# A change to a kernel

A Trainium2 kernel in Tile. Each change is traced through the code before it is run; then its result is given, and at the end why.

## The inputs

From the reference program:

~~~python
D_MODEL = 1024
BATCH = 1
SEQ = 512
DEPTH = 1
DEC_BATCH = 8
DEC_SEQ = 8
PAST_LEN = 2048
PAGE_SIZE = 128
HEAD_DIM = 64
FOX_HEADS = 8
FOX_KV_HEADS = 2
FOX_REP = FOX_HEADS // FOX_KV_HEADS
NSA_HEADS = 8
NSA_GROUPS = 2
NSA_REP = NSA_HEADS // NSA_GROUPS
CMP_STRIDE = 16
CMP_BLOCK = 2 * CMP_STRIDE
CMP_HIDDEN = 2 * HEAD_DIM
SEL_BLOCK = 64
N_SELECT = 16
WINDOW = 512
Q_BLOCK = 128
D_FF = 4 * D_MODEL
RMS_EPS = 1e-6
FORCE_BONUS = 1.0e4
FOX_QW = FOX_HEADS * HEAD_DIM
FOX_KVW = FOX_KV_HEADS * HEAD_DIM
NSA_QW = NSA_HEADS * HEAD_DIM
NSA_KVW = NSA_GROUPS * HEAD_DIM
IN_SPLITS = (FOX_QW, FOX_KVW, FOX_KVW, FOX_HEADS, NSA_QW, 6 * NSA_KVW, 3 * NSA_HEADS, 2 * D_MODEL)
IN_COLS = sum(IN_SPLITS)
IN_OFFSETS = tuple(int(o) for o in np.cumsum(IN_SPLITS)[:-1])
kernel_name = 'fox_nsa_gated_hybrid_step'
~~~

The reference program's inputs, by name, type and shape:

~~~text
x_prompt: float32 [1, 512, 1024]
x_sample: float32 [8, 8, 1024]
cache_fox_kv: float32 [1, 160, 128, 2, 2, 64]
cache_fox_logf: float32 [1, 160, 128, 8]
cache_nsa_kv: float32 [1, 160, 128, 4, 2, 64]
state_win_kv: float32 [1, 8, 512, 2, 2, 64]
page_table: int32 [8, 16]
c_prompt: float32 [1, 1024]
c_sample: float32 [8, 1024]
norm1_g: float32 [1, 1024]
norm2_g: float32 [1, 1024]
w_ada: float32 [1, 1024, 6144]
b_ada: float32 [1, 6144]
w_in: float32 [1, 1024, 4128]
b_fox_f: float32 [1, 8]
fox_qn_g: float32 [1, 64]
fox_kn_g: float32 [1, 64]
nsa_qn_g: float32 [1, 64]
nsa_kn_cmp_g: float32 [1, 64]
nsa_kn_slc_g: float32 [1, 64]
nsa_kn_win_g: float32 [1, 64]
cmp_pos_k: float32 [1, 32, 64]
cmp_w1_k: float32 [1, 2048, 128]
cmp_w2_k: float32 [1, 128, 64]
cmp_pos_v: float32 [1, 32, 64]
cmp_w1_v: float32 [1, 2048, 128]
cmp_w2_v: float32 [1, 128, 64]
w_br_fox: float32 [1, 512, 1024]
w_br_nsa: float32 [1, 512, 1024]
w_out: float32 [1, 1024, 1024]
w_up: float32 [1, 1024, 4096]
w_down: float32 [1, 4096, 1024]
~~~

## The kernel

This version passes the check below. Parts that the changes do not touch are left out, as marked.

~~~python
from contextlib import ExitStack, nullcontext
import concourse.bass as bass
import concourse.tile as tile
from concourse import mybir
F32 = mybir.dt.float32
F32R = mybir.dt.float32r
BF16 = mybir.dt.bfloat16
I32 = mybir.dt.int32
AF = mybir.ActivationFunctionType
OP = mybir.AluOpType
AX = mybir.AxisListType
P = 128
D = 1024
NK = D // P
SEQ = 512
NB = 8
NS = 64
NT = SEQ + NS
HALF = NT // 2
TOK = 2080
# ... lines 21 to 27 left out
TILES = [(0, 128), (128, 128), (256, 128), (384, 128), (512, 64)]
def dram(ap, offset, pattern):
    return bass.AP(tensor=ap.tensor, offset=ap.offset + offset, ap=pattern)
def three(a, b):
    return ((a[0], b[0]), (a[1], b[0]), (a[0], b[1]))
class Step:
# ... lines 34 to 39 stand in the diff
        self.keep = self.pool("keep", self.top)
        self.ps = self.top.enter_context(tc.tile_pool(name="ps", bufs=1, space=bass.MemoryType.PSUM))
        self.small = self.pool("small", self.top, bufs=2)
    def pool(self, name, ctx, bufs=1, **kw):
        return ctx.enter_context(self.tc.tile_pool(name=name, bufs=bufs, reuse_waits="tile", **kw))
    def bank(self, tag, bufs, name):
        return self.ps.tile([P, 512], F32, tag=tag, bufs=bufs, name=name)
    def trb(self, name):
        return self.bank("tr", 2, name)
    def mmb(self, name):
        return self.bank("mm", 4, name)
# ... lines 51 to 60 stand in the diff
        if op1 is None:
            self.nc.vector.tensor_scalar(out, a, s1, s2, op0=op0, **kw)
        else:
            self.nc.vector.tensor_scalar(out, a, s1, s2, op0=op0, op1=op1, **kw)
    def stt(self, out, a, s, b, op0, op1):
        self.nc.vector.scalar_tensor_tensor(out, a, s, b, op0=op0, op1=op1)
    def act(self, out, in_, f=AF.Copy, **kw):
        self.nc.scalar.activation(out, in_, f, **kw)
    def cp(self, out, in_):
        self.nc.vector.tensor_copy(out, in_)
# ... lines 71 to 76 left out
    def iota(self, out, pattern, base=0, mult=0):
        self.nc.gpsimd.iota(out, pattern=pattern, base=base, channel_multiplier=mult,
                            allow_small_or_imprecise_dtypes=True)
    def split(self, h, l, x, eng=None):
        self.act(h, x)
        (eng or self.nc.vector).tensor_tensor(l, x, h.bitcast(F32), op=OP.subtract)
# ... lines 83 to 98 left out
    def gather(self, out, rows, idx):
        self.nc.gpsimd.indirect_dma_start(out=out, out_offset=None, in_=rows,
                                          in_offset=bass.IndirectOffsetOnAxis(ap=idx, axis=0))
    def by_page(self, b, pieces):
        nc = self.nc
        for p in range(16):
            with self.tc.issue_after(self.paged[-16]) if len(self.paged) >= 16 else nullcontext():
                n = nc.sync.value_load(self.ptp[0:1, 16 * b + p:16 * b + p + 1], min_val=0, max_val=NPHYS - 1)
                page = self.I["cache_nsa_kv"][0, bass.ds(n, 1)].rearrange("o (q c) e g d -> (o q) c (e g d)", q=8)
                for t, cs, es in pieces:
                    ins = nc.sync.dma_start(t[8 * p:8 * p + 8], page[:, cs, es])
                self.paged.append(ins.ins)
    def stream(self, pool, src, shape, tag, uid, raws=2, bufs=2, parts=2):
        nc = self.nc
        wh = pool.tile(shape, F32R, tag=tag + "h", bufs=bufs, name=f"{tag}h{uid}")
        wl = pool.tile(shape, F32R, tag=tag + "l", bufs=bufs, name=f"{tag}l{uid}")
        n = shape[1] // parts
        for i in range(parts):
            s = slice(n * i, n * i + n)
            raw = pool.tile([P, n] + shape[2:], F32, tag=tag + "r", bufs=raws, name=f"{tag}r{uid}_{i}")
            for sl, a in src(s):
                nc.sync.dma_start(raw[sl], a)
            self.split(wh[:, s], wl[:, s], raw)
        return wh, wl
    @staticmethod
# ... lines 124 to 182 stand in the diff
        field("p31", [(OP.bitwise_and, 31)])
        field("g_row", [(OP.bitwise_and, 63), (OP.arith_shift_right, 5)])
        h_row = field("h_row", [(OP.bitwise_and, 63), (OP.arith_shift_right, 3)])
        sl = c("slope_i", [P, 1], I32)
# ... lines 187 to 219 stand in the diff
        nc.scalar.dma_start(c("bfox", [P, 8]), dram(I["b_fox_f"], 0, [[0, P], [1, 8]]))
# ... lines 221 to 229 stand in the diff
        nc.vector.memset(self.cT, 0.0)
        bc = self.trb("bc")
        for k in range(NK):
            self.tr(bc[:, 16 * k:16 * k + 9], c9t[:, P * k:P * k + P])
        self.ts(self.cT[:, :, 0:9], bc[:, 0:128].rearrange("p (k r) -> p k r", r=16)[:, :, 0:9], 0.5, None, OP.mult)
    def ada_load(self, ch, w):
        self.nc.sync.dma_start(w, self.I["w_ada"][0, :, 256 * ch:256 * ch + 256].rearrange("(k p) e -> p k e", p=P))
    def ada(self, ch, w, part, s):
        nc, cT, modT = self.nc, self.cT, self.modT
        pb = self.mmb(f"ada{ch}")
        for k in range(NK):
            j = k % 4
            self.mm(pb[32 * j:32 * j + 32, 0:256], cT[:, k, :], w[:, k, :], k < 4, k >= 4)
        self.copy(part, pb[:, 0:256])
        tb = self.trb(f"adat{ch}")
        for j in range(2):
            self.tr(tb[:, P * j:P * j + P], part[:, P * j:P * j + P])
# ... lines 247 to 257 stand in the diff
            e = ch % 2
            w = a[:, 2048 * e:2048 * e + 2048].rearrange("p (k c) -> p k c", k=NK)
            self.ada_load(ch, w)
# ... lines 261 to 297 stand in the diff
                for i in range(4):
# ... lines 299 to 305 stand in the diff
            self.tr(tb[:, P * kv:P * kv + P], part[:, P * kv:P * kv + P])
        self.nc.vector.tensor_reduce(self.cmpb, tb[:, 0:256].rearrange("p (k i r) -> p k r i", k=2, i=4)[:, :, 0, :],
                                     axis=AX.X, op=OP.add)
    def silu2(self, pool, hb, W, bias, tag, uid):
        xb = pool.tile([P, W], F32, tag=tag + "x", name=f"{tag}x{uid}")
        self.act(xb, hb, AF.Identity, bias=bias)
        th = pool.tile([P, W], F32, tag=tag + "t", bufs=2, name=f"{tag}t{uid}")
        self.act(th, xb, AF.Tanh, scale=0.5)
        self.stt(th, th, 1.0, xb, OP.add, OP.mult)
        return th
    def rms_cols(self, pool, ob, n, G, tag, uid):
        ov = ob[:n, 0:64 * G].rearrange("p (g d) -> p g d", d=64)
        sq = pool.tile([P, G, 64], F32, tag=tag + "q", name=f"{tag}q{uid}")
        self.act(sq[:n], ov, AF.Square)
        ss = self.small.tile([P, G], F32, tag=tag + "s", name=f"{tag}s{uid}")
        self.nc.vector.tensor_reduce(ss[:n], sq[:n], axis=AX.X, op=OP.add)
        rs = self.small.tile([P, G], F32, tag=tag + "r", name=f"{tag}r{uid}")
        self.rsqrt(rs[:n], ss[:n], 1.0 / 64)
# ... lines 324 to 386 stand in the diff
            cur, nxt = sc[i % 2], sc[(i + 1) % 2]
            self.tt(fl(nxt, 0, 16 - sh), fl(cur, 0, 16 - sh), fl(cur, sh, 16), OP.add)
            self.cp(fl(nxt, 16 - sh, 16), fl(cur, 16 - sh, 16))
        cur = sc[0]
        tot = pa.tile([P, NB, 8], F32, name="tot")
        self.cp(tot, cur[:, :, 0, :])
        xb = self.mmb("xsuf")
        self.mm(xb[:, 0:64], triS, tot.rearrange("p b h -> p (b h)"), True, True)
# ... lines 395 to 404 stand in the diff
        for h in range(2):
            tb = self.trb(f"nt{n}_{i}{h}")
# ... lines 407 to 419 stand in the diff
            self.tt(s, s, coef[:, k, 1:9, None].to_broadcast([P, NB, 8]), OP.mult)
            self.tt(s, s, shift[:, k, 1:9, None].to_broadcast([P, NB, 8]), OP.add)
    def split_rows(self, hf, hH, hL):
        for k in range(NK):
            self.split(hH[:, k], hL[:, k], hf[:, k])
    def split_pack(self, h2, x, eng=None):
        self.act(h2[:, 0:NT], x)
        for o, n, i in ((NT + NS, SEQ, 0), (NT, NS, SEQ)):
            (eng or self.nc.vector).tensor_tensor(h2[:, o:o + n], x[:, i:i + n], h2[:, i:i + n].bitcast(F32),
                                                  op=OP.subtract)
# ... lines 430 to 432 left out
    def rows_mm(self, pb, i, n, terms, c0=0):
        if i < 4:
            h, l = slice(P * i, P * i + P), slice(NT + NS + P * i, NT + NS + P * i + P)
            todo = [(a[:, s], w) for a, (wh, wl) in terms for s, w in ((h, wh), (l, wh), (h, wl))]
        else:
            todo = [(a[:, SEQ:SEQ + P], w) for a, ws in terms for w in ws]
        for c, (a, w) in enumerate(todo):
            self.mm(pb[:, 0:n], a, w, c == 0, c == len(todo) - 1)
    def zc(self, c0, n):
# ... lines 442 to 452 stand in the diff
                o = TOK + 2208 + 264 * (ci % 2)
                self.fold(self.zv(i, c0, n), pb[:, 0:n], self.r1[:NS, o:o + n])
    def head_norm(self, pz, uid, c0, nh, gain=None):
        nc = self.nc
        ss = self.small.tile([P, 5, nh], F32, tag=f"hss{nh}", name=f"hss{uid}")
        rs = self.small.tile([P, 5, nh], F32, tag=f"hrs{nh}", name=f"hrs{uid}")
        nc.vector.memset(ss[64:128, 4, :], 1.0)
        for i, (t0, m) in enumerate(TILES):
            if pz is None:
                sq = self.r1[:, TOK + 1056 + 512 * (i % 2):TOK + 1056 + 512 * (i % 2) + 64 * nh].rearrange(
                    "p (h d) -> p h d", d=64)
            else:
                sq = pz.tile([P, nh, 64], F32, tag="zsq", bufs=2, name=f"zsq{uid}{i}")
# ... lines 466 to 492 left out
        lf = lf3.rearrange("p i h -> p (i h)")
# ... lines 494 to 510 left out
    def sample_q(self, bd, c0, gi):
        self.nc.vector.memset(bd, 0.0)
        tb = self.trb(f"sq{gi}")
        for p in range(4):
            self.tr(tb[:, NS * p:NS * p + NS], self.zS[:, c0 + P * p:c0 + P * p + P])
        for g in range(2):
            for r in range(4):
                e, q = r % 2, 2 * g + r // 2
                self.act(bd[64 * g:64 * g + 64, :, g, r, :],
                         tb[64 * e:64 * e + 64, NS * q:NS * q + NS].rearrange("p (b t) -> p b t", t=8),
                         scale=self.gcol[64 * e:64 * e + 64, gi:gi + 1])
    def sample_kv(self):
        tb = self.trb("skn")
# ... lines 524 to 533 left out
        for kv in range(2):
# ... lines 535 to 544 left out
    def cmp_prompt_b(self, pk, pc):
        hb = self.mmb("phid")
        for jj in range(4):
            ws = []
            for n_ in "kv":
                w1 = pk.tile([P, 4, P], F32, tag="w1", bufs=4, name=f"pw1{n_}{jj}")
                self.nc.sync.dma_start(w1, self.I[f"cmp_w1_{n_}"][0, 512 * jj:512 * jj + 512].rearrange(
                    "(j p) h -> p j h", p=P))
                ws.append(w1)
            for i in range(4):
                n = 4 * jj + i
                for kv in range(2):
                    self.mm(hb[64 * kv:64 * kv + 64, 0:P], self.pxT[kv][:, n % 8, n // 8:n // 8 + 64], ws[kv][:, i, :],
                            n == 0, n == 15)
        self.phs = self.r1[:, TOK + 2080:TOK + 2208]
        self.copy(self.phs, hb[:, 0:P])
# ... lines 561 to 573 stand in the diff
    def cmp_prompt_e(self, pc):
        tb = self.trb("pkct")
        self.tr(tb[:, 0:32], self.pkn[:32].rearrange("p g d -> p (g d)"))
        kt = pc.tile([P, 32], F32, name="pkt")
        self.act(kt, tb[:, 0:32], scale=self.gcol[:, 2:3])
        for g in range(2):
            lo = slice(64 * g, 64 * g + 64)
            hi = slice(64 - 64 * g, 128 - 64 * g)
# ... lines 582 to 590 left out
    def prompt_attention(self, pk, pn, pp):
# ... lines 592 to 594 left out
        self.iota(cpos, [[16, 32]], base=31)
# ... lines 596 to 607 left out
        for br, r in [(br, r) for r in range(4) for br in ("slc", "win")] + [("fox", r) for r in range(4)]:
# ... lines 609 to 623 left out
            E = [None, None]
# ... lines 625 to 638 left out
                self.oT = self.keep.tile([P, 8, NT], F32, tag="r1", bufs=1, name="oT")
# ... lines 640 to 654 left out
    def kstack(self, pp, br, c0, tag="kst"):
        tb = self.trb(f"kt{br}")
# ... lines 657 to 670 left out
    def qstack(self, pp, which, c0, gi, rp, early=False):
# ... lines 672 to 697 left out
    def scores(self, pp, br, r, g, q, kst, row):
# ... lines 699 to 701 left out
        E = pp.tile([P, 1280], F32, tag="S", bufs=4, name=f"S{u}")
# ... lines 703 to 726 left out
        for ks in ((0,), (1,), (2, 3)):
# ... lines 728 to 746 left out
        ob = self.ob
# ... lines 748 to 780 left out
        tb = self.trb(f"ct{r}")
# ... lines 782 to 800 left out
        self.iota(cpos, [[16, 127]], base=31 - 2048)
        rc = s1.tile([P, 127], F32, name="rc")
        self.ts(rc, cpos, slope, None, OP.mult)
        pb = self.mmb("csc")
# ... lines 805 to 808 left out
        pc = s1.tile([P, 4, P], F32, name="pc")
# ... lines 810 to 819 left out
        tb = self.trb("cpt")
# ... lines 821 to 831 left out
        pb = self.mmb("imp")
# ... lines 833 to 864 left out
        pb = self.mmb("selx")
# ... lines 866 to 875 left out
        pb = self.mmb("gts")
# ... lines 877 to 888 left out
        pb = self.mmb("cumn")
# ... lines 890 to 892 left out
        tb = self.trb("ncnt")
# ... lines 894 to 939 left out
        self.iota(ramp, [[4, 4], [1, 4], [16, P]], base=-2048)
# ... lines 941 to 959 left out
        for hf in range(2):
# ... lines 961 to 972 left out
        nc, small = self.nc, self.small
# ... lines 974 to 1015 left out
        tb = self.trb(f"wk{b}")
# ... lines 1017 to 1020 left out
        pb = self.mmb(f"sn{b}")
# ... lines 1022 to 1027 left out
        pb = self.mmb(f"sw{b}")
# ... lines 1029 to 1053 left out
        ob = self.so
# ... lines 1055 to 1066 left out
        tb = self.trb(f"spw{b}")
# ... lines 1068 to 1087 left out
        nc, I = self.nc, self.I
# ... lines 1089 to 1131 left out
        for hf in range(2):
# ... lines 1133 to 1142 left out
        nc, I = self.nc, self.I
# ... lines 1144 to 1160 left out
    def mlp(self, pf, hH, hL, x2, acc):
        nc, I, O = self.nc, self.I, self.O
# ... lines 1163 to 1183 left out
        for blk in range(NBLK):
            us = up(blk)
            wd = []
            for q in range(2):
                v = I["w_down"][0, 512 * blk + 256 * q:512 * blk + 256 * q + 256, :].rearrange("(k p) c -> p k c", p=P)
                w = self.stream(pf, lambda s, v=v: [((slice(None),), v[:, s])], [P, 2, D], "wd", f"{blk}{q}",
                                raws=3, bufs=2)
                wd += [(w[0][:, k], w[1][:, k]) for k in range(2)]
            for i, (t0, m) in enumerate(TILES):
                for hf in range(2):
                    cs = slice(512 * hf, 512 * hf + 512)
# ... lines 1195 to 1209 left out
    def run(self):
        nc, I, O, keep = self.nc, self.I, self.O, self.keep
        self.modT = keep.tile([P, 48, 9], F32, name="modT")
        self.gate = keep.tile([P, 5, 24], F32, name="gate")
        self.logf = keep.tile([P, 5, 8], F32, name="logf")
        octx = ExitStack()
        op = self.pool("op", octx)
        self.kcT = op.tile([P, NB, P], F32, name="kcT")
        self.vc = op.tile([P, NB, P], F32, name="vc")
        self.Dt = op.tile([P, NB, 16, 8], F32, name="Dt")
        self.bdF = op.tile([P, NB, 2, 4, 8], F32, name="bdF")
        self.bdN = op.tile([P, NB, 2, 4, 8], F32, name="bdN")
        self.knT = op.tile([P, 3, NS], F32, name="knT")
# ... lines 1223 to 1265 stand in the diff
        self.r1 = keep.tile([P, 5 * D], F32, tag="r1", bufs=1, name="r1w")
        self.zS = self.r1[:NS, 0:TOK]
# ... lines 1268 to 1280 stand in the diff
            self.ada_later()
            self.cmp_prompt_a(pk, pc)
            self.project(pw, 2, 1816, 264, h2)
            self.ada_later()
            self.head_norm(None, "sk", C_SK, 2, 1)
            self.cmp_prompt_b(pk, pc)
            self.project(pw, 3, 512, 264, h2)
# ... lines 1288 to 1307 left out
            self.kslc = self.kstack(pk, "slc", C_SK, "w1")
            self.qnsa = self.qstack(pk, "nsa", C_NQ, 1, 0, early=True)
            self.project(pw, 7, 256, 256, h2)
            self.ada_later()
        with ExitStack() as c:
            pn = self.pool("pn", c)
            pp = self.pp = self.pool("pp", c)
            self.prompt_attention(pk, pn, pp)
        kctx.close()
# ... lines 1317 to 1323 stand in the diff
                self.sample_prepare(sq, s1)
            sp = self.pool("sp", c)
            self.sample_attention(sp)
        octx.close()
        mctx = ExitStack()
        pm = self.pool("pm", mctx)
        mix2 = pm.tile([P, NK, 2 * NT], F32R, name="mix2")
        with ExitStack() as c:
            pq = self.pool("pq", c)
            hH = pq.tile([P, NK, NT], F32R, name="hH2")
# ... lines 1334 to 1336 left out
        x2 = keep.tile([P, 5, D], F32, tag="r1", bufs=1, name="x2")
        hf = keep.tile([P, NK, NT], F32, tag="r2", bufs=1, name="hf2")
# ... lines 1339 to 1352 left out
    def x_rows(self, i):
        t0, m = TILES[i]
        return self.I["x_prompt"][0, t0:t0 + m] if i < 4 else self.I["x_sample"].rearrange("b t d -> (b t) d")
# ... lines 1356 to 1369 left out
def kernel(**inputs):
# ... lines 1371 to 1374 left out
    arrays, I, O = {}, {}, {}
    for name in INS:
        a = np.ascontiguousarray(inputs[name])
        arrays[f"in_{name}"] = a
        I[name] = nc.dram_tensor(f"in_{name}", a.shape, mybir.dt.from_np(a.dtype), kind="ExternalInput").ap()
    for name, shape in OUTS:
        O[name] = nc.dram_tensor(f"out_{name}", shape, F32, kind="ExternalOutput").ap()
# ... lines 1382 to 1385 left out
~~~

## The check

Each version is built for the chip and then run in the instruction-level simulator with its race detector on. The run must end, and the outputs must be finite and agree with the reference within bounds. A version can fail by a data race, a semaphore race, a deadlock, NaN or inf, wrong values, a read of memory that it has not written, or a refusal by the build. The simulator fills memory that was never written with NaN and refuses most reads of bytes that still belong to an earlier tile. Tile gives a tile its slot at its first write; tiles of one tag take their slots in the order in which the code first writes them, while other ready work may be reordered; a deadlock over slots is found when the kernel is built.

## Change 1, to the kernel above

~~~diff
--- before.py
+++ after.py
@@ -34,6 +34,7 @@
     def __init__(self, tc, I, O):
         self.tc, self.nc, self.I, self.O = tc, tc.nc, I, O
         self.turn = 0
+        self.chain = None
         self.paged = []
         self.top = ExitStack()
         self.const = self.pool("const", self.top)
@@ -51,10 +52,16 @@
     def accb(self, name):
         return self.bank("acc", 2, name)
     def mm(self, out, a, b, start, stop):
-        self.nc.tensor.matmul(out, a, b, start=start, stop=stop, skip_group_check=True)
+        self.link(self.nc.tensor.matmul(out, a, b, start=start, stop=stop, skip_group_check=True))
     def tr(self, out, in_):
         n = in_.shape[0]
-        self.nc.tensor.transpose(out, in_, self.identF[:n, :n])
+        self.link(self.nc.tensor.transpose(out, in_, self.identF[:n, :n]))
+    def link(self, ins):
+        if self.chain:
+            self.tc.add_manual_dep(ins.ins, self.chain, mybir.DependencyInfo(
+                mybir.DependencyClass.NoSync, mybir.DependencyReason.DATA), reason="order")
+        if self.chain is not None:
+            self.chain = ins.ins.name
     def tt(self, out, a, b, op):
         self.nc.vector.tensor_tensor(out, a, b, op=op)
     def ts(self, out, a, s1, s2, op0, op1=None, **kw):
@@ -124,59 +131,74 @@
     def cols(w, c0, n):
         v = w[0, :, c0:c0 + n].rearrange("(k p) c -> p k c", p=P)
         return lambda s: [((slice(None),), v[:, s])]
-    def constants(self, pa, pd):
-        nc, I, const, small = self.nc, self.I, self.const, self.small
-        ts, cp = self.ts, self.cp
-        def c(name, shape, dt=F32):
-            t = const.tile(shape, dt, name=name)
-            setattr(self, name, t)
-            return t
-        pt = c("pt", [P, NB], I32)
-        ptr = pa.tile([16, NB], I32, name="ptr")
+    def const_tile(self, name, shape, dt=F32):
+        t = self.const.tile(shape, dt, name=name)
+        setattr(self, name, t)
+        return t
+    def field(self, name, ops):
+        t = self.const.tile([P, 1], I32, name=name + "_i")
+        src = self.pidx
+        for op, v in ops:
+            self.ts(t, src, v, None, op)
+            src = t
+        self.cp(self.const_tile(name, [P, 1]), src)
+        return t
+    def page_rows(self, pe):
+        nc, I, ts, cp, c = self.nc, self.I, self.ts, self.cp, self.const_tile
+        ptr = pe.tile([16, NB], I32, name="ptr")
         nc.sync.dma_start(ptr, dram(I["page_table"], 0, [[1, 16], [16, NB]]))
-        self.c9 = pd.tile([9, D], F32, tag="ro", bufs=4, name="c9")
-        nc.sync.dma_start(self.c9[0:1], I["c_prompt"])
-        nc.sync.dma_start(self.c9[1:9], I["c_sample"])
-        self.cmp_raw(pa)
         nc.sync.dma_start(c("ptp", [1, P], I32), I["page_table"].rearrange("b n -> (b n)")[None, :])
-        pidx = c("pidx", [P, 1], I32)
-        nc.gpsimd.iota(pidx, pattern=[[0, 1]], base=0, channel_multiplier=1)
-        pgi = pa.tile([16, P], I32, name="pgi")
+        pgi = pe.tile([16, P], I32, name="pgi")
         nc.gpsimd.iota(pgi, pattern=[[1, 16], [0, 8]], base=0, channel_multiplier=-1)
-        pgs = pa.tile([16, P], F32, name="pgs")
+        nc.gpsimd.iota(c("pidx", [P, 1], I32), pattern=[[0, 1]], base=0, channel_multiplier=1)
+        nc.gpsimd.iota(c("jp", [P, P], I32), pattern=[[1, P]], base=0, channel_multiplier=-1)
+        pgs = pe.tile([16, P], F32, name="pgs")
         ts(pgs, pgi, 0.0, None, OP.is_equal)
-        ptf = pa.tile([16, NB], F32, name="ptf")
+        self.field("t_row", [(OP.bitwise_and, 7)])
+        ptf = pe.tile([16, NB], F32, name="ptf")
         cp(ptf, ptr)
         b0 = self.trb("b0")
         self.mm(b0[:, 0:NB], pgs, ptf, True, True)
-        cp(pt, b0[:, 0:NB])
-        jp = c("jp", [P, P], I32)
-        nc.gpsimd.iota(jp, pattern=[[1, P]], base=0, channel_multiplier=-1)
-        def field(name, ops):
-            t = const.tile([P, 1], I32, name=name + "_i")
-            src = pidx
-            for op, v in ops:
-                ts(t, src, v, None, op)
-                src = t
-            f = c(name, [P, 1])
-            cp(f, src)
-            return t
-        field("t_row", [(OP.bitwise_and, 7)])
+        cp(c("pt", [P, NB], I32), b0[:, 0:NB])
         self.ck_idx = c("ck_idx", [P, NB], I32)
-        ts(self.ck_idx, pt, 8.0, self.t_row, OP.mult, OP.add)
+        ts(self.ck_idx, self.pt, 8.0, self.t_row, OP.mult, OP.add)
         self.tok_idx = c("tok_idx", [P, 2, 16, NB], I32)
-        for h in range(2):
-            for j in range(16):
-                ts(self.tok_idx[:, h, j, :], self.ck_idx, 32.0, float(2 * j + h), OP.mult, OP.add)
+        for j in range(16):
+            ts(self.tok_idx[:, 0, j, :], self.ck_idx, 32.0, float(2 * j), OP.mult, OP.add)
+        ts(c("identF", [P, P]), self.jp, 0.0, None, OP.is_equal)
+        self.nsa_rows = I["cache_nsa_kv"].rearrange("o n t (h e) g d -> (o n t h) (e g d)", h=2)
+        self.fox_rows = I["cache_fox_kv"].rearrange("o n (q t) e g d -> (o n q) (t e g d)", q=32)
+        self.lf_rows = I["cache_fox_logf"].rearrange("o n (q t) h -> (o n q) (t h)", q=8)
+    def constants(self):
+        nc, I, ts, cp, c = self.nc, self.I, self.ts, self.cp, self.const_tile
+        gains = c("gains", [8, P])
+        pos = c("pos", [32, P])
+        chan = c("chan", [64, P])
+        for i, n in enumerate("kv"):
+            nc.scalar.dma_start(pos[16 * i:16 * i + 16], I[f"cmp_pos_{n}"].rearrange("o (j c) d -> (o j) (c d)", c=2))
+        nc.scalar.dma_start(chan[0:48], I["b_ada"].rearrange("o (j p) -> (o j) p", p=P))
+        nc.scalar.dma_start(chan[48:56], I["norm1_g"].rearrange("o (j p) -> (o j) p", p=P))
+        nc.scalar.dma_start(chan[56:64], I["norm2_g"].rearrange("o (j p) -> (o j) p", p=P))
+        for i, n in enumerate(["fox_qn_g", "nsa_qn_g", "nsa_kn_cmp_g"]):
+            nc.scalar.dma_start(gains[i:i + 1].rearrange("o (a d) -> o a d", a=2),
+                                dram(I[n], 0, [[64, 1], [0, 2], [1, 64]]))
+        b1 = self.trb("b1")
+        self.tr(b1[:, 72:104], pos)
+        self.tr(b1[:, 8:72], chan)
+        self.tr(b1[:, 0:3], gains[0:3])
+        cp(c("posT", [P, 32]), b1[:, 72:104])
+        cp(c("chT", [P, 64]), b1[:, 8:72])
+        gcol = c("gcol", [P, 3])
+        ts(gcol[:, 0:2], b1[:, 0:2], 0.125, None, OP.mult)
+        cp(gcol[:, 2:3], b1[:, 2:3])
+    def late_constants(self):
+        nc, I, ts, c, jp, field = self.nc, self.I, self.ts, self.const_tile, self.jp, self.field
+        for j in range(16):
+            ts(self.tok_idx[:, 1, j, :], self.ck_idx, 32.0, float(2 * j + 1), OP.mult, OP.add)
         self.q_idx = c("q_idx", [P, 4, NB], I32)
         for h in range(4):
             ts(self.q_idx[:, h, :], self.ck_idx, 4.0, float(h), OP.mult, OP.add)
-        self.nsa_rows = I["cache_nsa_kv"].rearrange("o n t (h e) g d -> (o n t h) (e g d)", h=2)
-        self.fox_rows = I["cache_fox_kv"].rearrange("o n (q t) e g d -> (o n q) (t e g d)", q=32)
-        self.lf_rows = I["cache_fox_logf"].rearrange("o n (q t) h -> (o n q) (t h)", q=8)
-        ts(c("identF", [P, P]), jp, 0.0, None, OP.is_equal)
-        ones = c("ones", [P, P])
-        nc.vector.memset(ones, 1.0)
+        nc.vector.memset(c("ones", [P, P]), 1.0)
         field("prow", [])
         field("p_hi", [(OP.arith_shift_right, 3)])
         field("p63", [(OP.bitwise_and, 63)])
@@ -187,33 +209,6 @@
         ts(sl, h_row, -1.0, 126.0, OP.mult, OP.add)
         ts(sl, sl, 23, None, OP.logical_shift_left)
         self.slope = sl.bitcast(F32)
-        gains = c("gains", [8, P])
-        for i, n in enumerate(["fox_qn_g", "nsa_qn_g", "nsa_kn_cmp_g"]):
-            nc.scalar.dma_start(gains[i:i + 1].rearrange("o (a d) -> o a d", a=2),
-                              dram(I[n], 0, [[64, 1], [0, 2], [1, 64]]))
-        pos = c("pos", [32, P])
-        for i, n in enumerate("kv"):
-            nc.scalar.dma_start(pos[16 * i:16 * i + 16], I[f"cmp_pos_{n}"].rearrange("o (j c) d -> (o j) (c d)", c=2))
-        chan = c("chan", [64, P])
-        nc.scalar.dma_start(chan[0:48], I["b_ada"].rearrange("o (j p) -> (o j) p", p=P))
-        nc.scalar.dma_start(chan[48:56], I["norm1_g"].rearrange("o (j p) -> (o j) p", p=P))
-        nc.scalar.dma_start(chan[56:64], I["norm2_g"].rearrange("o (j p) -> (o j) p", p=P))
-        b1 = self.trb("b1")
-        self.tr(b1[:, 0:3], gains[0:3])
-        self.tr(b1[:, 8:72], chan)
-        self.tr(b1[:, 72:104], pos)
-        gcol = c("gcol", [P, 3])
-        ts(gcol[:, 0:2], b1[:, 0:2], 0.125, None, OP.mult)
-        cp(gcol[:, 2:3], b1[:, 2:3])
-        cp(c("chT", [P, 64]), b1[:, 8:72])
-        cp(c("posT", [P, 32]), b1[:, 72:104])
-    def late_constants(self):
-        nc, I, ts = self.nc, self.I, self.ts
-        const, jp = self.const, self.jp
-        def c(name, shape, dt=F32):
-            t = const.tile(shape, dt, name=name)
-            setattr(self, name, t)
-            return t
         kgain = c("kgain", [P, 3, 64])
         for i, n in enumerate(["fox_kn_g", "nsa_kn_slc_g", "nsa_kn_win_g"]):
             nc.scalar.dma_start(kgain[:, i, :], dram(I[n], 0, [[0, P], [1, 64]]))
@@ -221,9 +216,12 @@
         ts(c("identB", [P, P], BF16), jp, 0.0, None, OP.is_equal)
         ts(c("diagB", [P, P], BF16), jp, 0.0, NEG, OP.is_gt, OP.mult)
         ts(c("triU", [P, P]), jp, 0.0, None, OP.is_ge)
-    def ada_start(self, pa):
-        nc, c9 = self.nc, self.c9
-        c9t = pa.tile([9, D], F32, tag="ro", bufs=4, name="c9t")
+    def ada_start(self, pl):
+        nc = self.nc
+        c9 = pl.tile([9, D], F32, tag="ro", bufs=4, name="c9")
+        nc.sync.dma_start(c9[0:1], self.I["c_prompt"])
+        nc.sync.dma_start(c9[1:9], self.I["c_sample"])
+        c9t = pl.tile([9, D], F32, tag="ro", bufs=4, name="c9t")
         self.act(c9t, c9, AF.Tanh, scale=0.5)
         self.stt(c9t, c9t, 1.0, c9, OP.add, OP.mult)
         self.cT = self.adw[:, 4736:4992].rearrange("p (k r) -> p k r", k=NK)
@@ -247,11 +245,12 @@
         nc.vector.tensor_reduce(s, tb[:, 0:256].rearrange("p (j g r) -> p j r g", j=2, g=4)[:, :, 0:9, :],
                                 axis=AX.X, op=OP.add)
         self.tt(modT[:, 2 * ch:2 * ch + 2, :], s, self.chT[:, 2 * ch:2 * ch + 2, None].to_broadcast([P, 2, 9]), OP.add)
-    def ada_first(self, pa, ch):
-        w = pa.tile([P, NK, 256], F32, tag="wada", bufs=2, name=f"wada{ch}")
+    def ada_first_load(self, pe, ch):
+        w = self.adas[ch] = pe.tile([P, NK, 256], F32, tag="big", bufs=3, name=f"wada{ch}")
         self.ada_load(ch, w)
-        self.ada(ch, w, pa.tile([P, 256], F32, tag="adap", bufs=2, name=f"adap{ch}"),
-                 pa.tile([P, 2, 9], F32, tag="adas", bufs=2, name=f"adas{ch}"))
+    def ada_first(self, pe, ch):
+        self.ada(ch, self.adas[ch], pe.tile([P, 256], F32, tag="adap", bufs=2, name=f"adap{ch}"),
+                 pe.tile([P, 2, 9], F32, tag="adas", bufs=2, name=f"adas{ch}"))
     def ada_later(self, n=1):
         a = self.adw
         for ch in range(self.adn, min(self.adn + n, 24)):
@@ -261,37 +260,37 @@
             self.ada(ch, w, a[:, 4096 + 256 * e:4352 + 256 * e],
                      a[:, 4608 + 18 * e:4626 + 18 * e].rearrange("p (j r) -> p j r", j=2))
         self.adn = min(self.adn + n, 24)
-    def cmp_raw(self, pa):
-        self.w1raw = []
+    def cmp_raw(self, pe, kv):
+        n = "kv"[kv]
+        raw = pe.tile([P, 16, P], F32, tag="big", bufs=3, name=f"w1raw{n}")
+        self.nc.sync.dma_start(raw, self.I[f"cmp_w1_{n}"][0].rearrange("(j p) h -> p j h", p=P))
+        self.w1raw.append(raw)
+    def cmp_weights(self, pl):
+        r1 = self.keep.tile([P, 5 * D], F32R, tag="r1", bufs=1, name="w1hlk")
+        w1 = [r1[:, 0:4 * D].rearrange("p (e j h) -> p e j h", e=2, j=16),
+              pl.tile([P, 2, 16, P], F32R, name="w1hlv")]
+        self.cmpw = [(w[:, 0], w[:, 1]) for w in w1]
+        for i in (0, 2, 1, 3):
+            for kv in range(2):
+                s = slice(4 * i, 4 * i + 4)
+                self.split(w1[kv][:, 0, s], w1[kv][:, 1, s], self.w1raw[kv][:, s])
+        self.ring = []
+        for i in range(3):
+            xh = pl.tile([P, 514], F32R, name=f"xh{i}") if i else r1[:, 4 * D:4 * D + 514]
+            xl = pl.tile([P, 514], F32R, name=f"xl{i}")
+            self.nc.vector.memset(xh[:, 512:514].bitcast(F32), 0.0)
+            self.nc.vector.memset(xl[:, 512:514].bitcast(F32), 0.0)
+            self.ring.append((xh, xl))
+    def cmp_second(self):
+        self.w2 = []
         for n in "kv":
-            raw = pa.tile([P, 16, P], F32, tag="big", bufs=2, name=f"w1raw{n}")
-            self.nc.sync.dma_start(raw, self.I[f"cmp_w1_{n}"][0].rearrange("(j p) h -> p j h", p=P))
-            self.w1raw.append(raw)
-    def cmp_weights(self, pa, pb):
-        nc, I = self.nc, self.I
-        self.cmpw = []
-        self.cmpb = self.keep.tile([P, 2], F32, name="cmpb")
-        for kv, n in enumerate("kv"):
-            raw = self.w1raw[kv]
-            w1 = (self.keep.tile([P, 2, 16, P], F32R, tag="r1", bufs=1, name="w1hlk") if kv == 0
-                  else pa.tile([P, 2, 16, P], F32R, name="w1hlv"))
-            for i in range(4):
-                s = slice(4 * i, 4 * i + 4)
-                self.split(w1[:, 0, s], w1[:, 1, s], raw[:, s])
             w2 = self.keep.tile([P, 64], F32, name=f"w2{n}")
             w2r = self.keep.tile([P, 64], F32, name=f"w2raw{n}")
-            nc.scalar.dma_start(w2r, I[f"cmp_w2_{n}"][0])
+            self.nc.scalar.dma_start(w2r, self.I[f"cmp_w2_{n}"][0])
             self.ts(w2, w2r, 0.5, None, OP.mult)
-            self.cmpw.append((w1[:, 0], w1[:, 1], w2, self.cmpb[:, kv:kv + 1]))
-        self.ring = []
-        for i in range(4):
-            xh = pa.tile([P, 514], F32R, name=f"xh{i}")
-            xl = pa.tile([P, 514], F32R, name=f"xl{i}")
-            nc.vector.memset(xh[:, 512:514].bitcast(F32), 0.0)
-            nc.vector.memset(xl[:, 512:514].bitcast(F32), 0.0)
-            self.ring.append((xh, xl))
-        self.ringn = 0
-    def cmp_bias(self, pa):
+            self.w2.append(w2)
+    def cmp_bias(self, pe):
+        self.cmpb = self.keep.tile([P, 2], F32, name="cmpb")
         pb = self.mmb("posb")
         for kv in range(2):
             for j in range(4):
@@ -299,7 +298,7 @@
                     n = 16 * kv + 4 * j + i
                     self.mm(pb[32 * i:32 * i + 32, P * kv:P * kv + P], self.posT[:, n:n + 1].to_broadcast([P, 32]),
                             self.w1raw[kv][:, 4 * j + i, :], j == 0, j == 3)
-        part = pa.tile([P, 256], F32, tag="adap", bufs=2, name="posp")
+        part = pe.tile([P, 256], F32, tag="adap", bufs=2, name="posp")
         self.act(part, pb[:, 0:256])
         tb = self.trb("posbt")
         for kv in range(2):
@@ -324,63 +323,135 @@
         kn = pool.tile([P, G, 64], F32, tag=tag + "n", name=f"{tag}n{uid}")
         self.tt(kn[:n], ov, rs[:n, :, None].to_broadcast([n, G, 64]), OP.mult)
         return kn
-    def cmp_load(self, pa, b, q):
-        if b in (5, 7):
-            if q % 2 == 0:
-                self.pg = pa.tile([P, 8, 256], F32, tag="cpg", bufs=2, name=f"cpg{b}_{q}")
-                self.by_page(b, [(self.pg, slice(4 * q, 4 * q + 8), slice(0, 256))])
-            r = self.pg[:, 4 * (q % 2):4 * (q % 2) + 4]
-        else:
-            r = pa.tile([P, 4, 256], F32, tag="craw", bufs=6, name=f"craw{b}_{q}")
+    BY_PAGE = (2, 3, 6)
+    def cmp_pages(self, pe, b):
+        self.cpg[b] = pe.tile([P, 16, 256], F32, tag="cpg", bufs=2, name=f"cpg{b}")
+        self.by_page(b, [(self.cpg[b], slice(0, 16), slice(0, 256))])
+    def cmp_load(self, pe, n):
+        i, q = n // 4, n % 4
+        rs = []
+        for b in (2 * i, 2 * i + 1):
+            if b in self.BY_PAGE:
+                rs.append(self.cpg[b][:, 4 * q:4 * q + 4])
+                continue
+            r = pe.tile([P, 4, 256], F32, tag="craw", bufs=4, name=f"craw{b}_{q}")
             for c in range(4):
                 self.gather(r[:, c, :], self.nsa_rows, self.tok_idx[:, 0, 4 * q + c, b:b + 1])
-        o = pa.tile([P, 2, 2, 4, 64], F32, tag="ro", bufs=4, name=f"ro{b}_{q}")
-        self.cp(o.rearrange("p e g c d -> p c e g d"), r.rearrange("p c (e g d) -> p c e g d", e=2, g=2))
-        return o
-    def cmp_start(self, pa, i):
-        self.hid = [(self.mmb if i % 2 else self.accb)(f"hid{i}{kv}") for kv in range(2)]
-    def cmp_step(self, pa, i, j):
-        if j % 2 == 0:
-            self.ros = [self.cmp_load(pa, b, j // 2) for b in (2 * i, 2 * i + 1)]
+            rs.append(r)
+        self.raws[n] = rs
+    def cmp_order(self, pl, n):
+        self.ros[n] = []
+        for e, r in enumerate(self.raws.pop(n)):
+            o = pl.tile([P, 2, 2, 4, 64], F32, tag="ro", bufs=4, name=f"ro{n}_{e}")
+            self.cp(o.rearrange("p e g c d -> p c e g d"), r.rearrange("p c (e g d) -> p c e g d", e=2, g=2))
+            self.ros[n].append(o)
+    def rows_turn(self, u):
+        n, j, kv = u // 4, (u // 2) % 8, u % 2
+        xh, xl = self.ring[u % 3]
+        tb = self.trb(f"ct{u}")
+        for s in range(2):
+            for g in range(2):
+                self.tr(tb[:, P * (2 * s + g):P * (2 * s + g) + P],
+                        self.ros[n][s][:, kv, g, 2 * (j % 2):2 * (j % 2) + 2, :].rearrange("p c d -> p (c d)"))
+        self.split(xh[:, 0:512], xl[:, 0:512], tb)
+    def cmp_hidden(self, u):
+        i, j, kv = u // 16, (u // 2) % 8, u % 2
+        if u % 16 == 0:
+            self.hid[i] = [(self.accb if i % 2 else self.mmb)(f"hid{i}{e}") for e in range(2)]
+        wh, wl = self.cmpw[kv]
+        n = 6 * j
+        for w, x in three((wh, wl), self.ring[u % 3]):
+            for half in range(2):
+                self.mm(self.hid[i][kv], w[:, 8 * half + j, :], x[:, half:half + 512], n == 0, n == 47)
+                n += 1
+    def cmp_act(self, pl, i):
+        self.ths = [self.silu2(pl, self.hid[i][kv], 512, self.cmpb[:, kv:kv + 1], "cs", f"{i}{kv}") for kv in range(2)]
+    def cmp_out(self, pl, i, kv):
+        ob = self.mmb(f"co{i}{kv}")
+        for s in range(4):
+            self.mm(ob[:, 64 * s:64 * s + 64], self.ths[kv][:, P * s:P * s + P], self.w2[kv], True, True)
+        if kv == 0:
+            self.kn = self.rms_cols(pl, ob, P, 4, "kn", f"{i}")
+        else:
+            self.cp(self.vc[:, 2 * i:2 * i + 2, :], ob[:, 0:256].rearrange("p (b e) -> p b e", b=2))
+    def cmp_keys(self, i):
+        tb = self.trb(f"kct{i}")
+        for j in range(2):
+            self.tr(tb[:, P * j:P * j + P], self.kn[:, 2 * j:2 * j + 2, :].rearrange("p g d -> p (g d)"))
+        self.act(self.kcT[:, 2 * i:2 * i + 2, :], tb[:, 0:256].rearrange("p (b n) -> p b n", b=2),
+                 scale=self.gcol[:, 2:3])
+    def first_stage(self, pl, pe, hf):
+        nc = self.nc
+        self.chain = ""
+        self.w1raw, self.cpg, self.raws, self.ros, self.hid, self.adas = [], {}, {}, {}, {}, {}
+        xs = []
+        def load_x():
+            k = len(xs)
+            xs.append(pe.tile([P, D], F32, tag="x", bufs=2, name=f"x{k}"))
+            nc.sync.dma_start(xs[k][:TILES[k][1]], self.x_rows(k))
+        def norm(k):
+            self.norm_tile(xs[k], 0, k, xs[k], hf, junk=pl.tile([P, D], F32, tag="ro", bufs=4, name=f"sq{k}"))
+        self.page_rows(pe)
+        self.cmp_load(pe, 0)
+        self.cmp_load(pe, 1)
+        self.cmp_raw(pe, 0)
+        load_x()
+        self.cmp_raw(pe, 1)
+        self.ada_start(pl)
+        self.constants()
+        self.cmp_weights(pl)
+        self.cmp_second()
+        load_x()
+        self.cmp_bias(pe)
+        norm(0)
+        self.cmp_pages(pe, 2)
+        ada = [4, 0, 5, 1, 6, 2, 7, 3]
+        todo = {u: [] for u in range(64)}
+        for k in range(4):
+            todo[1 + 4 * k] += [lambda k=k: norm(k + 1)]
+        for k in range(3):
+            todo[2 * k] += [load_x]
+        for k in range(8):
+            todo[4 * k] += [lambda k=k: self.ada_first_load(pe, ada[k])]
+            todo[7 + 4 * k] += [lambda k=k: self.ada_first(pe, ada[k])]
+        todo[1] += [lambda: self.cmp_pages(pe, 3)]
+        todo[8] += [self.late_constants]
+        todo[32] += [lambda: self.cmp_pages(pe, 6)]
+        todo[36] += [lambda: self.forget_load(pe)]
+        todo[50] += [lambda: self.forget_sums(pe)]
+        for k in range(4):
+            todo[40 + 3 * k] += [lambda k=k: self.modulate(0, hf, range(2 * k, 2 * k + 2))]
+        todo[52] += [lambda: nc.sync.dma_start(self.hfd, hf)]
+        for i in range(3):
+            todo[16 * i + 15] += [lambda i=i: self.cmp_act(pl, i)]
+            todo[16 * i + 18] += [lambda i=i: self.cmp_out(pl, i, 0)]
+            todo[16 * i + 19] += [lambda i=i: self.cmp_out(pl, i, 1)]
+            todo[16 * i + 22] += [lambda i=i: self.cmp_keys(i)]
+        self.cmp_order(pl, 0)
+        self.rows_turn(0)
+        for u in range(64):
+            n = u // 4
+            if u % 4 == 0 and n + 2 < 16:
+                self.cmp_load(pe, n + 2)
+            if u % 4 == 1 and n + 1 < 16:
+                self.cmp_order(pl, n + 1)
+            if u + 1 < 64:
+                self.rows_turn(u + 1)
+            self.cmp_hidden(u)
+            for f in todo[u]:
+                f()
+        self.chain = None
+        self.cmp_act(pl, 3)
         for kv in range(2):
-            wh, wl = self.cmpw[kv][0:2]
-            hb = self.hid[kv]
-            xh, xl = self.ring[self.ringn % len(self.ring)]
-            self.ringn += 1
-            tb = self.trb(f"ct{i}{kv}{j}")
-            for s in range(2):
-                for g in range(2):
-                    self.tr(tb[:, P * (2 * s + g):P * (2 * s + g) + P],
-                            self.ros[s][:, kv, g, 2 * (j % 2):2 * (j % 2) + 2, :].rearrange("p c d -> p (c d)"))
-            self.split(xh[:, 0:512], xl[:, 0:512], tb)
-            n = 6 * j
-            for w, x in three((wh, wl), (xh, xl)):
-                for half in range(2):
-                    self.mm(hb, w[:, 8 * half + j, :], x[:, half:half + 512], n == 0, n == 47)
-                    n += 1
-    def cmp_act(self, pa, i):
-        return [self.silu2(pa, self.hid[kv], 512, self.cmpw[kv][3], "cs", f"{i}{kv}") for kv in range(2)]
-    def cmp_end(self, pa, i, ths):
-        for kv in range(2):
-            w2, th = self.cmpw[kv][2], ths[kv]
-            ob = self.mmb(f"co{i}{kv}")
-            for s in range(4):
-                self.mm(ob[:, 64 * s:64 * s + 64], th[:, P * s:P * s + P], w2, True, True)
-            if kv == 0:
-                kn = self.rms_cols(pa, ob, P, 4, "kn", f"{i}")
-                tb = self.trb(f"kct{i}")
-                for j in range(2):
-                    self.tr(tb[:, P * j:P * j + P], kn[:, 2 * j:2 * j + 2, :].rearrange("p g d -> p (g d)"))
-                self.act(self.kcT[:, 2 * i:2 * i + 2, :], tb[:, 0:256].rearrange("p (b n) -> p b n", b=2),
-                         scale=self.gcol[:, 2:3])
-            else:
-                self.cp(self.vc[:, 2 * i:2 * i + 2, :], ob[:, 0:256].rearrange("p (b e) -> p b e", b=2))
+            self.cmp_out(pl, 3, kv)
+        self.cmp_keys(3)
+    def forget_load(self, pa):
+        self.lf = [pa.tile([P, NB, 16, 8], F32, tag="big", bufs=3, name=f"lf{i}") for i in range(2)]
+        for b in range(NB):
+            self.gather(self.lf[0][:, b].rearrange("p c h -> p (c h)"), self.lf_rows, self.ck_idx[:, b:b + 1])
     def forget_sums(self, pa):
-        nc = self.nc
-        sc = [pa.tile([P, NB, 16, 8], F32, tag="big", bufs=2, name=f"lf{i}") for i in range(2)]
-        for b in range(NB):
-            self.gather(sc[0][:, b].rearrange("p c h -> p (c h)"), self.lf_rows, self.ck_idx[:, b:b + 1])
-        triS = pa.tile([P, P], F32, name="triS")
+        nc, sc = self.nc, self.lf
+        triS = pa.tile([P, 256], F32, tag="adap", bufs=2, name="triS")[:, 0:P]
         self.ts(triS, self.jp, 0.0, None, OP.is_lt)
         fl = lambda t, a, e: t[:, :, a:e, :].rearrange("p b c h -> p b (c h)")
         for i, sh in enumerate((1, 2, 4, 8)):
@@ -395,10 +466,10 @@
         self.cp(tot, xb[:, 0:64].rearrange("p (b h) -> p b h", h=8))
         self.tt(self.Dt[:, :, 0:15, :], cur[:, :, 1:16, :], tot[:, :, None, :].to_broadcast([P, NB, 15, 8]), OP.add)
         self.cp(self.Dt[:, :, 15, :], tot)
-    def norm_tile(self, sq, n, i, x, hf):
+    def norm_tile(self, sq, n, i, x, hf, junk=None):
         t0, m = TILES[i]
         ss = self.small.tile([P, 1], F32, tag="nss", name=f"nss{n}_{i}")
-        self.act(sq[:m], x[:m], AF.Square, accum_out=ss[:m])
+        self.act((sq if junk is None else junk)[:m], x[:m], AF.Square, accum_out=ss[:m])
         rs = self.small.tile([P, 1], F32, tag="nrs", name=f"nrs{n}_{i}")
         self.rsqrt(rs[:m], ss[:m], 1.0 / D)
         self.ts(sq[:m], x[:m], rs[:m], None, OP.mult)
@@ -407,13 +478,16 @@
             for k in range(4):
                 self.tr(tb[:, P * k:P * k + m], sq[:m, 512 * h + P * k:512 * h + P * k + P])
             self.copy(hf[:, 4 * h:4 * h + 4, t0:t0 + m], tb.rearrange("p (k t) -> p k t", k=4)[:, :, 0:m])
-    def modulate(self, n, hf):
+    def modulate(self, n, hf, ks=range(NK)):
         mod = self.modT
-        coef = self.keep.tile([P, NK, 9], F32, tag="coef", bufs=1, name=f"coef{n}")
-        self.stt(coef, mod[:, 24 * n + 8:24 * n + 16, :], 1.0,
-                 self.chT[:, 48 + 8 * n:56 + 8 * n, None].to_broadcast([P, NK, 9]), OP.add, OP.mult)
+        if ks[0] == 0:
+            self.coef = self.keep.tile([P, NK, 9], F32, tag="coef", bufs=1, name=f"coef{n}")
+        coef = self.coef
+        a, e = ks[0], ks[-1] + 1
+        self.stt(coef[:, a:e], mod[:, 24 * n + 8 + a:24 * n + 8 + e, :], 1.0,
+                 self.chT[:, 48 + 8 * n + a:48 + 8 * n + e, None].to_broadcast([P, e - a, 9]), OP.add, OP.mult)
         shift = mod[:, 24 * n:24 * n + 8, :]
-        for k in range(NK):
+        for k in ks:
             v = hf[:, k, 0:SEQ]
             self.ts(v, v, coef[:, k, 0:1], shift[:, k, 0:1], OP.mult, OP.add)
             s = hf[:, k, SEQ:NT].rearrange("p (b t) -> p b t", t=8)
@@ -442,11 +516,13 @@
         return self.zF[:, :, c0:c0 + n] if c0 < C_NQ else self.zN[:, :, c0 - C_NQ:c0 - C_NQ + n]
     def zv(self, i, c0, n):
         return self.zc(c0, n)[:, i] if i < 4 else self.zS[:, c0:c0 + n]
-    def project(self, pw, ci, c0, n, h2):
+    def project(self, pw, ci, c0, n, h2, between=()):
         w = self.stream(pw, self.cols(self.I["w_in"], c0, n), [P, NK, n], "win", ci, raws=3)
         for i, (t0, m) in enumerate(TILES):
             pb = self.mmb(f"z{ci}_{i}")
-            self.rows_mm(pb, i, n, [(h2[:, k], (w[0][:, k, :], w[1][:, k, :])) for k in range(NK)])
+            self.rows_mm(pb, i, n, [(h2[k], (w[0][:, k, :], w[1][:, k, :])) for k in range(NK)])
+            if i < len(between):
+                between[i]()
             if i < 4:
                 self.copy(self.zv(i, c0, n), pb[:, 0:n])
             else:
@@ -561,13 +637,13 @@
     def cmp_prompt_c(self, pc):
         tb = self.trb("phT")
         self.tr(tb[:, 0:P], self.phs)
-        self.pth = [self.silu2(pc, tb[:, 64 * kv:64 * kv + 64], 64, self.cmpw[kv][3], "ps", str(kv)) for kv in range(2)]
+        self.pth = [self.silu2(pc, tb[:, 64 * kv:64 * kv + 64], 64, self.cmpb[:, kv:kv + 1], "ps", str(kv)) for kv in range(2)]
     def cmp_prompt_d(self, pc):
         ob = self.mmb("pco")
         for kv in range(2):
             for g in range(2):
                 self.mm(ob[:32, 128 * kv + 64 * g:128 * kv + 64 * g + 64], self.pth[kv][:, 32 * g:32 * g + 32],
-                        self.cmpw[kv][2], True, True)
+                        self.w2[kv], True, True)
         self.pvs = pc.tile([32, P], F32, name="pvs")
         self.cp(self.pvs, ob[:32, 128:256])
         self.pkn = self.rms_cols(pc, ob, 32, 2, "pn", "")
@@ -1223,43 +1299,11 @@
         self.vnew = op.tile([NS, 3, P], F32, name="vnew")
         self.adw = keep.tile([P, 5 * D], F32, tag="r2", bufs=1, name="adw")
         hf = self.adw[:, 0:NK * NT].rearrange("p (k t) -> p k t", k=NK)
-        with ExitStack() as c:
-            pa, pb, pd = [self.pool(n, c) for n in ("pa", "pb", "pd")]
-            self.constants(pb, pd)
-            xs = []
-            def load_x():
-                k = len(xs)
-                xs.append(pd.tile([P, 2, D], F32, tag="cpg", bufs=2, name=f"x{k}"))
-                nc.sync.dma_start(xs[k][:TILES[k][1], 0], self.x_rows(k))
-            load_x()
-            load_x()
-            self.ada_start(pd)
-            self.cmp_weights(pa, pb)
-            self.late_constants()
-            ths = None
-            ada = [4, 5, 6, 7, 0, 1, 2, 3]
-            for i in range(4):
-                self.cmp_start(pd, i)
-                for j in range(NK):
-                    self.cmp_step(pd, i, j)
-                    if j % 2 == 1 and ada:
-                        self.ada_first(pb, ada.pop(0))
-                    if (i, j) == (0, 4):
-                        self.cmp_bias(pb)
-                    if j == 1 and i:
-                        self.cmp_end(pd, i - 1, ths)
-                    if i == 0 and j < 5:
-                        self.norm_tile(xs[j][:, 1], 0, j, xs[j][:, 0], hf)
-                        if len(xs) < 5:
-                            load_x()
-                    if (i, j) == (2, 0):
-                        self.modulate(0, hf)
-                        hfd = self.tc.dram_tile([P, NK, NT], F32, name="hfd")
-                        nc.sync.dma_start(hfd, hf)
-                    if (i, j) == (2, 4):
-                        self.forget_sums(pb)
-                ths = self.cmp_act(pd, i)
-            self.cmp_end(pd, 3, ths)
+        self.hfd = self.tc.dram_tile([P, NK, NT], F32, name="hfd")
+        actx = ExitStack()
+        pl, pe = [self.pool(n, actx) for n in ("pl", "pe")]
+        self.first_stage(pl, pe, hf)
+        actx.close()
         zctx = ExitStack()
         self.zF = self.pool("zf", zctx, side="right").tile([P, 4, C_NQ], F32, name="zF")
         self.zN = self.pool("zn", zctx).tile([P, 4, TOK - C_NQ], F32, name="zN")
@@ -1268,13 +1312,12 @@
         kctx = ExitStack()
         pk = self.pool("pk", kctx)
         with ExitStack() as c:
-            ph = self.pool("ph", c)
-            h2 = ph.tile([P, NK, 2 * NT], F32R, name="h2")
+            pw, pc, ph = [self.pool(n, c, side="right") for n in ("pw", "pc", "ph")]
+            h2 = []
             for k in range(NK):
-                self.split_pack(h2[:, k], hf[:, k])
+                h2.append(ph.tile([P, 2 * NT], F32R, name=f"h2_{k}"))
+                self.split_pack(h2[k], hf[:, k])
             self.adn = 8
-            pc = self.pool("pc", c)
-            pw = self.pool("pw", c)
             self.project(pw, 0, 1288, 264, h2)
             self.ada_later()
             self.project(pw, 1, 1552, 264, h2)
@@ -1317,7 +1360,7 @@
         zctx.close()
         with ExitStack() as c:
             hf = keep.tile([P, NK, NT], F32, tag="r2", bufs=1, name="hf1b")
-            nc.sync.dma_start(hf, hfd)
+            nc.sync.dma_start(hf, self.hfd)
             sq = self.pool("sq", c)
             with ExitStack() as c1:
                 s1 = self.pool("s1", c1)
~~~

### Trace

1. Hunks in diff order.
- `__init__`, `mm`, `tr`, `link`: while `self.chain` is not None, every matmul and transpose gets a NoSync edge to the previous one.
- `constants` becomes `const_tile`, `field`, `page_rows`, `constants`, `late_constants`. The tables and `identF` move; `tok_idx[:, 1]` and `q_idx` go to `late_constants`.
- `ada_start`: `c9` and `c9t` are now in pool `pl`, tag "ro", bufs 4. `ada_first` is split into a load (tag "big", bufs 3) and the compute.
- `cmp_raw` is per kv, tag "big". `cmp_weights` puts `w1hlk` in "r1" as [P, 5120]; the ring drops from 4 pairs to 3.
- `cmp_second`, `cmp_bias`, `cmp_load`, `cmp_order`, `rows_turn`, `cmp_hidden`, `cmp_act`, `cmp_out`, `cmp_keys`: the compression loop becomes a 64-step pipeline over tags "cpg" (2), "craw" (4), "ro" (4) and PSUM tags "tr", "mm", "acc".
- `first_stage` is the new schedule. `forget_load` and `forget_sums` use "big" and "adap".
- `norm_tile` takes `junk`; `modulate` takes `ks`.
- `project`: `h2` is a list, with an optional `between`. `cmp_prompt_c` and `cmp_prompt_d` read `self.cmpb` and `self.w2`.
- `run`: pools `pl` and `pe`, `self.hfd`, right-side pools `pw`, `pc`, `ph`.

2. Does the chain switch on? `first_stage` sets `self.chain = ""`. The first `mm` (in `page_rows`) calls `link`: the empty string is falsy, so no edge is made, but `if self.chain is not None` stores its name. Each later call adds an edge from the new instruction to the stored name, and then replaces the name. TensorE work is therefore scheduled strictly in code order until `self.chain = None`. Both `norm_tile` and `rows_turn` go through `self.tr`, so both are in the chain.

3. Is each moved name written before its first read? `page_rows` writes `pidx` and `jp`, then calls `field("t_row", ...)`, and writes `pt`, `ck_idx`, `tok_idx[:, 0]` and `identF`. The first gathers follow and use only `tok_idx[:, 0, ...]`. `ada_start` transposes with `identF`, already written. `constants` writes `posT` before `cmp_bias` reads it, and `chT` before the first `ada` at u=7. `cmpb` is written before u=15. These close on code order.

4. Tag "big", three slots. `w1rawk` and `w1rawv` take two; `wada4` at u=0 takes the third. `wada0` at u=4 needs a slot of a raw weight, whose last readers are the splits in `cmp_weights` and the matmuls in `cmp_bias`, all earlier in code. That closes. Tag "craw", four slots: loads 0 and 1 take four; load 2 would come at u=0, but its b is 0 and 1 again (i = 2 // 4 = 0), so it needs two slots. They are freed by `cmp_order(pl, 0)`, placed before the loop. That closes too.

5. Tag "x", two slots: `x0` and `x1` precede `norm(0)`; `x2` loads at todo[0], after `norm(0)`'s transposes. No cycle there.

6. Tag "mm", four banks: `hid00` and `hid01` hold two from u=0 until `cmp_act(pl, 0)` at u=15. `ada4` at u=7 and `ada0` at u=11 use the other two. hid 1 is in "acc". `cmp_out` at u=18 and 19 has two or more banks to draw on. Ring of 3: `rows_turn(u + 1)` writes slot (u+1) % 3, last read by `cmp_hidden(u - 2)`, earlier in code.

7. Tag "ro", four slots of 4 KiB. Who takes them, in code order?
- `c9`, `c9t` in `ada_start`; last readers are its transposes. Free afterwards.
- `sq0`, the junk of `norm(0)`: written by one ACT Square and never read. Free afterwards.
- `ro0_0`, `ro0_1` from `cmp_order(pl, 0)`, before the loop: two slots.
- u=0: `cmp_load(pe, 2)`, `rows_turn(1)`, `cmp_hidden(0)`, then loads. No "ro".
- u=1: `if u % 4 == 1 and n + 1 < 16` holds with n=0, so `cmp_order(pl, 1)` takes `ro1_0` and `ro1_1`: four slots in use. Then `rows_turn(2)`, `cmp_hidden(1)`, then todo[1], whose first entry is `norm(1)`, from `todo[1 + 4 * k]` with k=0.

8. `norm(1)` calls `norm_tile(..., junk=pl.tile([P, D], F32, tag="ro", bufs=4, name="sq1"))`. This is a fifth tile. Can a slot be free by then? `ros[0]` is read by `rows_turn(u)` for u=0..3. `rows_turn(3)` has n=0, j=1, kv=1 and reads `self.ros[0][s][:, 1, g, 2:4, :]` for both s. It is called at u=2, after todo[1]. So both `ro0` tiles are still live. `ro1_0` and `ro1_1` are read by `rows_turn(4)` through `rows_turn(7)`, later still.

9. Could the scheduler run `rows_turn(3)` ahead of `norm(1)`, or give `sq1` its slot before `ro1`? The first is barred by the chain: `rows_turn(3)`'s transposes follow `cmp_hidden(2)`? Correction: in iteration u=2, `rows_turn(u + 1)` precedes `cmp_hidden(u)`, so they follow directly on the last transposes of todo[1]. Those are `norm(1)`'s, since `cmp_pages(pe, 3)` has only DMAs. The second is barred because tiles of one tag are first written in code order, and `ro1` comes before `sq1`.

10. Do `norm(1)`'s transposes really need `sq1`? `self.act((sq if junk is None else junk)[:m], x[:m], AF.Square, accum_out=ss[:m])` writes `sq1` and `ss` in one instruction. `rs` comes from `ss`, `self.ts(sq[:m], x[:m], rs[:m], ...)` scales x by `rs`, and the transposes read that result. So the cycle is:
- Square(1) waits for a "ro" slot;
- the earliest slot is released after `rows_turn(3)`'s transposes;
- these follow `norm(1)`'s transposes by the chain;
- those wait for Square(1).
No timing changes it. Before the change, `norm_tile` squared into its own `x` tile, which took nothing from "ro", and TensorE work had no chain.

11. Remaining places, briefly. `modulate` in pairs reads modT columns 8+a..8+e and a..e; all eight `ada` parts end at u=35, before u=40. `hfd` is stored at u=52, after the last pair at u=49. `h2[k]` in `rows_mm` matches the list. The SBUF total rests on left-out lines and cannot be formed exactly; in pools `pl` and `pe`, "big" 24, "cpg" 32, "craw" 16, "ro" 16 and `w1hlv` 16 KiB dominate, and no overrun shows in the printed lines.

12. Weighing: the "ro" cycle at u=1 is certain on every schedule and is found while the kernel is built, before any simulation. The same pattern would recur for `sq2` at u=5. No other printed line fails earlier. The forecast is a deadlock over slots.

Verdict before the run: it deadlocks (chance of passing: 4 in 100).

### Result

The version deadlocked.

~~~text
DeadlockException: Deadlock detected!
Tile hssfk_3535 (needed by I-3537, InstMemset from kernel.py::535) is waiting for a slot of tag 'hss2' of pool 'small' (bufs=2); all of that tag's slots are held by hsssk_3089, hsswk_3325.
Tile r1w_2574 (needed by I-2925, InstMemset from kernel.py::615) is waiting for a slot of tag 'r1' of pool 'keep' (bufs=1); all of that tag's slots are held by w1hlk_230.
Tile sq1_577 (needed by I-579, InstActivation from kernel.py::75) is waiting for a slot of tag 'ro' of pool 'pl' (bufs=4); all of that tag's slots are held by ro0_0_504, ro0_1_506, ro1_0_560, ro1_1_562.
Tile craw4_0_1419 (needed by I-1422, InstDMACopy from kernel.py::107) is waiting for a slot of tag 'craw' of pool 'pe' (bufs=4); all of that tag's slots are held by craw0_2_515, craw0_3_800, craw1_2_528, craw1_3_813.
Tile x3_785 (needed by I-786, InstDMACopy from kernel.py::391) is waiting for a slot of tag 'x' of pool 'pe' (bufs=2); all of that tag's slots are held by x1_267, x2_556.
Tile wada1_1122 (needed by I-1123, InstDMACopy from kernel.py::234) is waiting for a slot of tag 'big' of pool 'pe' (bufs=3); all of that tag's slots are held by wada0_841, wada4_558, wada5_950.
Tile cpg6_1672 (needed by I-1682, InstDMACopy from kernel.py::116) is waiting for a slot of tag 'cpg' of pool 'pe' (bufs=2); all of that tag's slots are held by cpg2_343, cpg3_611.
If the tiles on a line above must be live at the same time, raise bufs= for their tag or give some of them another tag.
  line 1425, in kernel: with tile.TileContext(nc, **TC) as tc:
~~~

## Trying a fix

Steps 7 to 10 found this: `sq1_577` wants a fifth "ro" slot while `ro0_0_504`, `ro0_1_506`, `ro1_0_560` and `ro1_1_562` hold all four. The norm must follow the transposes that free `ro0`. The same `todo` line also places norms 2 to 4 wrongly.

~~~diff
--- before.py
+++ after.py
@@ -409,5 +409,5 @@
         todo = {u: [] for u in range(64)}
         for k in range(4):
-            todo[1 + 4 * k] += [lambda k=k: norm(k + 1)]
+            todo[2 + 4 * k] += [lambda k=k: norm(k + 1)]
         for k in range(3):
             todo[2 * k] += [load_x]
~~~

At u = 4k + 2, `rows_turn(4k + 3)` precedes the norm in the chain, so two "ro" slots come free without it. `norm(1)` still precedes the load of `x3` in `todo[2]`; `x4` merely waits for `norm(2)`, as before. The next `cmp_order` needs only the Square finished. "big", "cpg", "craw" and the PSUM tags close by code order. No tile is added; the space total, left-out lines and later stages remain the risk. Chance of passing: 77 in 100.

The patched version passed the check.

The pass confirms that the cycle is gone without touching the chain or the slot count. The patch cures the fault for the check; it was not run on a chip. Norms 1 to 4 each stand one step later in the code. Forecast: "The next `cmp_order` needs only the Square finished" is false: its copies also wait for their raws and for `ro0`'s last transposes. Cause: "must follow" holds only while the junk stays in "ro" with four slots; another tag in `norm` is another place to mend.

## Why change 1 failed

A tile waits for its slot at first write, and no slot is released before the last use of the tile that holds it; a use ordered behind the waiting work can never free it. The slot rule is stated under "The check", and the message names the four holders. Before the change the square went into the norm's own `x` tile, and no chain linked TensorE's work.

On a chip. The build stops while the instructions are being ordered, so no program exists and nothing reaches a chip.

The trace in hindsight. The forecast was right, and steps 7 to 10 decided it. Some side statements are false. Step 7, "last readers are its transposes": that holds for `c9t`; `c9` is last read by `self.stt(c9t, c9t, 1.0, c9, OP.add, OP.mult)`. Step 9, "has only DMAs": `cmp_pages` goes through `by_page`, which also issues `nc.sync.value_load`; it still adds no TensorE work. Step 6, "hold two from u=0": `cmp_hidden(0)` has kv=0 and writes only `hid00`; `hid01` is first written by `cmp_hidden(1)`, so it takes its bank at u=1, which changes nothing in that count. Step 12's recurrence at u=5 was not run on its own. Step 11 left the space total open for left-out lines; the patched version moves four norms by one step and adds no tile, so its pass settles that the rest fits. Step 10 rested partly on `rsqrt`, whose body is left out.

To carry over. When a change forces an engine's work into code order, check each tile on a shared tag at its first write: count the live tiles of the tag, and see whether the use that would free a slot is now ordered behind the work that waits for it.
